# A change to a kernel

A Trainium2 kernel in Tile. Each change is traced through the code before it is run; then its result is given, and at the end why.

## The inputs

From the reference program:

~~~python
D_MODEL = 2048
BATCH = 1
SEQ = 256
DEPTH = 1
DEC_BATCH = 8
DEC_SEQ = 1
PAST_LEN = 2048
PAGE_SIZE = 128
N_BRANCH = 3
BRANCH_WIDTH = D_MODEL // 2
SGU_GROUPS = 8
SGU_CHUNK = 128
SGU_GROUP_WIDTH = BRANCH_WIDTH // SGU_GROUPS
HG_HEADS = 8
HG_DK = BRANCH_WIDTH // HG_HEADS
HG_DV = BRANCH_WIDTH // HG_HEADS
GLA_HEADS = 4
GLA_DK_TOTAL = BRANCH_WIDTH // 2
GLA_DK = GLA_DK_TOTAL // GLA_HEADS
GLA_DV = BRANCH_WIDTH // GLA_HEADS
GLA_RANK = 16
GLA_TAU = 16.0
D_FF = 4 * D_MODEL
REC_CHUNK = 64
EPS = 1e-6
IN_SPLITS = (2 * BRANCH_WIDTH, BRANCH_WIDTH, BRANCH_WIDTH, BRANCH_WIDTH, BRANCH_WIDTH, GLA_DK_TOTAL, GLA_DK_TOTAL, BRANCH_WIDTH, BRANCH_WIDTH, GLA_RANK, N_BRANCH * D_MODEL)
IN_WIDTH = sum(IN_SPLITS)
kernel_name = 'hybrid_sgu_hgrn2_gla_decoder_step'
_drawn_inputs = setup_inputs
def setup_inputs(seed: int = 0) -> dict:
    key = jax.random.key(seed)
    ks = jax.random.split(key, 32)
    def nrm(k, shape, scale):
        return jax.random.normal(k, shape, jnp.float32) * scale
    def gain(k, shape):
        return 1.0 + 0.1 * jax.random.normal(k, shape, jnp.float32)
    return {
        'x_prompt': nrm(ks[0], (BATCH, SEQ, D_MODEL), 1.0),
        'x_sample': nrm(ks[1], (DEC_BATCH, DEC_SEQ, D_MODEL), 1.0),
        'state_hgrn': nrm(ks[2], (DEPTH, DEC_BATCH, HG_HEADS, HG_DK, HG_DV), 0.5),
        'state_gla': nrm(ks[3], (DEPTH, DEC_BATCH, GLA_HEADS, GLA_DK, GLA_DV), 0.5),
        'c_prompt': nrm(ks[4], (BATCH, D_MODEL), 1.0),
        'c_sample': nrm(ks[5], (DEC_BATCH, D_MODEL), 1.0),
        'w_ada': nrm(ks[6], (DEPTH, D_MODEL, 6 * D_MODEL), 0.5 * D_MODEL ** -0.5),
        'b_ada': nrm(ks[7], (DEPTH, 6 * D_MODEL), 0.01),
        'g_pre_mix': gain(ks[8], (DEPTH, D_MODEL)),
        'g_post_mix': gain(ks[9], (DEPTH, D_MODEL)),
        'g_pre_mlp': gain(ks[10], (DEPTH, D_MODEL)),
        'g_post_mlp': gain(ks[11], (DEPTH, D_MODEL)),
        'w_in': nrm(ks[12], (DEPTH, D_MODEL, IN_WIDTH), D_MODEL ** -0.5),
        'sgu_ln_g': gain(ks[13], (DEPTH, BRANCH_WIDTH)),
        'sgu_ln_b': nrm(ks[14], (DEPTH, BRANCH_WIDTH), 0.01),
        'sgu_w_s': nrm(ks[15], (DEPTH, SGU_GROUPS, SGU_CHUNK, SGU_CHUNK), SGU_CHUNK ** -0.5),
        'sgu_b_s': gain(ks[16], (DEPTH, SGU_GROUPS, SGU_CHUNK)),
        'hg_lb': nrm(ks[17], (DEPTH, BRANCH_WIDTH), 1.0),
        'hg_norm_g': gain(ks[18], (DEPTH, HG_DV)),
        'gla_w_up': nrm(ks[19], (DEPTH, GLA_RANK, GLA_DK_TOTAL), GLA_RANK ** -0.5),
        'gla_b_up': nrm(ks[20], (DEPTH, GLA_DK_TOTAL), 0.1),
        'gla_norm_g': gain(ks[21], (DEPTH, GLA_DV)),
        'w_branch': nrm(ks[22], (DEPTH, N_BRANCH, BRANCH_WIDTH, D_MODEL), BRANCH_WIDTH ** -0.5),
        'w_out': nrm(ks[23], (DEPTH, D_MODEL, D_MODEL), D_MODEL ** -0.5),
        'w_mlp_up': nrm(ks[24], (DEPTH, D_MODEL, D_FF), D_MODEL ** -0.5),
        'w_mlp_down': nrm(ks[25], (DEPTH, D_FF, D_MODEL), D_FF ** -0.5),
    }
def setup_inputs(seed=0):
    import zlib
    import numpy as np
    out = dict(_drawn_inputs(seed))
    spreads = {}
    factors = {'sgu_ln_b': 5.788, 'sgu_b_s': 2.796, 'hg_norm_g': 3.735, 'gla_norm_g': 3.447}
    for name, (base, spread) in spreads.items():
        noise = np.random.default_rng([zlib.crc32(name.encode()), seed]).standard_normal(out[name].shape)
        drawn = base * np.exp(spread * noise) if base else spread * noise
        out[name] = __import__('jax').numpy.asarray(drawn.astype(out[name].dtype))
    for name, factor in factors.items():
        out[name] = (out[name] * factor).astype(out[name].dtype)
    return out
~~~

## The kernel

This version passes the check below. Parts that the changes do not touch are left out, as marked.

~~~python
from contextlib import ExitStack
import concourse.bass as bass
import concourse.tile as tile
from concourse import mybir
from concourse._compat import with_exitstack
F32 = mybir.dt.float32
F32R = mybir.dt.float32r
I32 = mybir.dt.int32
AF = mybir.ActivationFunctionType
ALU = mybir.AluOpType
PSUM = bass.MemoryType.PSUM
DRAM = bass.MemoryType.DRAM
P = 128
D = 2048
KT = D // P
NP = 256
NS = 8
NT = NP + NS
NC = 1 + NS
BW = 1024
FF = 8192
EPS = 1e-6
GLA_TAU = 16.0
GLA_SCALE = 128.0 ** -0.5
LEVELS = (16, 8, 4, 2, 1)
KC = 4
CW = 256
RAW_BUFS = 4
ADA_RAW = 2
SPLIT_BUFS = 6
NBLK = 28
CHUNKS = (2, 2, 4, 4, 4)
LOAD_AT = (
    (),
    (0, 0, 1, 1, 2, 2, 3, 4),
    (7, 7, 8, 8, 9, 9, 10, 10, 11, 11, 12, 12, 12, 13, 13, 13),
    (16, 17, 18, 19, 20, 21, 22, 23, 25, 26, 26, 27, 28, 29, 29, 30),
    (33, 34, 35, 36, 37, 38, 39, 40, 42, 43, 43, 44, 45, 46, 46, 47),
)
RATES = ((1.8, 0.5), (1.6, 0.5), (1.25, 0.5), (1.0, 0.5))
ST_BUFS = 4
VB_BUFS = 2
N_PRE = 6
PRE_AT = (2, 3, 4)
ADA_BATCH = (4, 8)
ADA_LEAD = 3
PAIRED = 72
LOAD_AHEAD = 5
SPLIT_AHEAD = 2
N_BRANCH = 3
READY = object()
SLOT_WAIT = 4
HELD_OWED = 1.0
LEVELS_HELD = 3
FETCHED = 3
AGE = 2
ADA_LAND = 4
FETCH = 256
FETCH_AT = 105
FETCH_MAX = 176
LEVEL_N = 128
QUIET = 6
TURN_OUT = 2
TURN_IN = 2
TURN_RATE = 0.35
@with_exitstack
def hybrid_step_kernel(
    ctx: ExitStack,
    tc: tile.TileContext,
    x_prompt, x_sample, state_hgrn, state_gla, c_prompt, c_sample, w_ada, b_ada,
    g_pre_mix, g_post_mix, g_pre_mlp, g_post_mlp, w_in, sgu_ln_g, sgu_ln_b, sgu_w_s,
    sgu_b_s, hg_lb, hg_norm_g, gla_w_up, gla_b_up, gla_norm_g, w_branch, w_out,
    w_mlp_up, w_mlp_down, consts, masks,
    y_prompt, y_sample, hgrn_prompt, gla_prompt, hgrn_sample, gla_sample, sgu_v_sample,
):
    nc = tc.nc
    V, S = nc.vector, nc.scalar
    class Products:
        def __init__(self):
            self.n, self.short = 0, {}
        def matmul(self, out, w, x, **kw):
            self.n += 4 if w.dtype == F32 else 2
            return nc.tensor.matmul(out, w, x, **kw)
        def transpose(self, *a):
            self.n += 2
            return nc.tensor.transpose(*a)
        def spread(self, n):
            c, at = divmod(self.n - FETCH_AT, FETCH)
            a = min(n, FETCH - at)
            return {c: self.short.get(c, 0) + a, c + 1: n - a}
        def room(self, n):
            return max(self.spread(n).values()) <= FETCH_MAX
    T = Products()
    cp = ctx.enter_context(tc.tile_pool(name="cp", bufs=1))
    blkp = ctx.enter_context(tc.tile_pool(name="blkp", bufs=NBLK))
    rawp = ctx.enter_context(tc.tile_pool(name="rawp", bufs=RAW_BUFS))
    splp = ctx.enter_context(tc.tile_pool(name="splp", bufs=SPLIT_BUFS))
    tp = ctx.enter_context(tc.tile_pool(name="tp", bufs=2))
    dp = ctx.enter_context(tc.tile_pool(name="dp", bufs=1, space=DRAM))
    pmm = ctx.enter_context(tc.tile_pool(name="pmm", bufs=2, space=PSUM))
    psm = ctx.enter_context(tc.tile_pool(name="psm", bufs=3, space=PSUM))
    pada = ctx.enter_context(tc.tile_pool(name="pada", bufs=1, space=PSUM))
    uid = [0]
    def nm(s):
        uid[0] += 1
        return f"{s}_{uid[0]}"
    def blk(shape=None, dt=F32):
        shape = shape or [P, 4, NT]
        return blkp.tile(shape, dt, tag="b", name=nm("b"))
    def sm(shape=None):
        return psm.tile(shape or [P, 512], F32, tag="sm", name=nm("sm"))
    def tmp(shape, tag, bufs=2):
        return tp.tile(shape, F32, tag=tag, name=nm(tag), bufs=bufs)
    def const(shape, name, dt=F32):
        return cp.tile(shape, dt, tag=name, name=name)
    def mul(o, a, b):
        V.tensor_tensor(o, a, b, op=ALU.mult)
    def add(o, a, b):
        V.tensor_tensor(o, a, b, op=ALU.add)
    def sub(o, a, b):
        V.tensor_tensor(o, a, b, op=ALU.subtract)
    def split(src, hi, lo):
        S.copy(hi, src)
        sub(lo, src, hi.bitcast(F32))
    def apart(v):
        return v.rearrange("p n (r c) -> p n r c", r=2)
    def by_two(v):
# ... lines 128 to 146 left out
    xt = [[blk([P, 1024]) for _ in range(2)] for _ in range(2)]
# ... lines 148 to 199 left out
    def rstd_small(ms, scale, out):
# ... lines 201 to 207 left out
        for _ in range(3):
# ... lines 209 to 216 left out
        S.activation(out, ms, AF.Sqrt, scale=scale, bias=eps)
# ... lines 218 to 268 left out
    def x_transposed(k, ps=None):
# ... lines 270 to 273 left out
        if k % 4 == 0:
            S.copy(dst, ps)
# ... lines 276 to 281 left out
    def ada_am(acc, n):
        am = tmp([P, 512], "gt")
        S.copy(am[:, 0:n], acc[:, 0:n])
# ... lines 285 to 290 left out
    class Rounds:
        def __init__(self):
            self.todo, self.ws, self.done, self.at = [], [], None, 0
            self.pace, self.batch, self.gap = 5, 1, 0
        def load(self, place=None):
            r, k = self.todo.pop(0)
            ws = []
            for i in range(2):
                if place or self.ws:
                    w = blk([P, 1024])
                else:
                    w = rawp.tile([P, 1024], F32, tag="araw", name=nm("araw"), bufs=ADA_RAW)
                c0 = r * D + i * 1024
                nc.sync.dma_start(w, w_ada[0, k * P:(k + 1) * P, c0:c0 + 1024])
                ws.append(w)
            self.ws.append((r, k, ws))
            self.at = now[0]
        def full(self):
            if not self.ws:
                return False
            left = sum(1 for t in self.todo if t[0] == self.ws[0][0])
            return len(self.ws) >= self.batch or left == 0
        def due(self):
            if self.ws:
                return self.full() and now[0] >= self.at + ADA_LAND
            return self.done is not None and not self.todo and now[0] >= self.at + 2 * ADA_LAND
        def tick(self):
            if self.todo and not self.full() and now[0] >= self.at + (self.gap or self.pace):
                self.load()
        def steps(self, n=None):
            if self.done:
                r, am = self.done
                self.done = None
                rows = ada_rows(am, 512)
                ch = slice(r * KT, (r + 1) * KT)
                add(
                    mod[:, ch, :].rearrange("p (j i) c -> p i j c", i=4),
                    rows[:, :, :, 0:NC],
                    badaT[:, ch].rearrange("p (j i) -> p i j", i=4).unsqueeze(3).to_broadcast([P, 4, 4, NC]),
                )
            n = len(self.ws) if n is None else n
            for r, k, ws in self.ws[:n]:
                if k == 0:
                    self.acc = pada.tile([P, 512], F32, tag="ada", name=nm("ada"))
                for j in range(4):
                    T.matmul(self.acc[32 * j:32 * j + 32, :], cT[:, k, :], ws[j // 2][:, j % 2 * 512:j % 2 * 512 + 512], start=k == 0, stop=k == KT - 1)
                if k == KT - 1:
                    self.done = r, ada_am(self.acc, 512)
            del self.ws[:n]
        def drain(self):
            while self.todo or self.ws or self.done:
                if self.todo and not self.full():
                    self.load()
# ... lines 344 to 346 left out
    now = [0]
    class Queue:
        def __init__(self):
            self.g, self.owed, self.held = [], 0.0, None
        def step(self):
            self.held = None
            try:
                c = next(self.g[0])
                if c is READY:
                    t = now[0]
                    self.held = lambda: now[0] > t
# ... lines 358 to 361 left out
            except StopIteration:
                self.g.pop(0)
# ... lines 364 to 371 left out
        def drain(self, gen=None):
            while self.g and (gen is None or gen in self.g):
                if self.held is not None and not self.held():
                    now[0] += 1
# ... lines 376 to 382 left out
    def run(gen):
        for _ in gen:
# ... lines 385 to 415 left out
    def load_due():
        while to_load and to_load[0][0] <= step[0]:
            _, part, b = to_load.pop(0)
            part.load(b)
    class First:
# ... lines 421 to 424 left out
        def load(self, b):
            queue = nc.gpsimd if self.k0 else nc.sync
            w = blk([P, self.kn, 2, self.n * P])
            w1 = w_ada[0, :, 0:2 * D].rearrange("k (r c) -> k r c", r=2)
            for i in range(self.kn):
                k = b * self.kn + i
                queue.dma_start(w[:, i], w1[k * P:(k + 1) * P, :, self.k0 * P:(self.k0 + self.n) * P])
            self.w[b] = w.rearrange("p k r c -> p k (r c)")
            self.at[b] = step[0]
        def steps(self, b):
            w = self.w.pop(b)
# ... lines 436 to 441 left out
        def rows(self):
            k0, n = self.k0, self.n
            rows = ada_rows(self.am, n * 64)
# ... lines 445 to 447 left out
            for i in range(ni):
                add(
                    both.rearrange("p r (j i) c -> p i r j c", i=ni)[:, i],
                    rows[:, i, :, 0:NC].rearrange("p (r j) c -> p r j c", r=2),
# ... lines 452 to 467 left out
        def paced(self):
# ... lines 469 to 477 left out
            yield from self.rows()
# ... lines 479 to 515 left out
    class Stream:
# ... lines 517 to 519 left out
        def load(self, i):
            w, k, n, c0, width = self.items[i]
            if i < PAIRED and n == 4:
                assert self.items[i + 1][1:4] == (k, n, c0 + width)
                self.raw[i], self.raw[i + 1] = [], []
                spare = i % 6 == 4 and i < PAIRED - 20
                for h in range(2):
                    if spare:
                        t = rawp.tile([P, 2, 2 * width], F32, tag="araw", name=nm("araw"), bufs=ADA_RAW)
                    else:
                        t = rawp.tile([P, 2, 2 * width], F32, tag="raw", name=nm("raw"))
                    r0 = (k + 2 * h) * P
                    nc.sync.dma_start(t, w[r0:r0 + 2 * P, c0:c0 + 2 * width].rearrange("(k p) c -> p k c", p=P))
                    self.raw[i].append(t[:, :, 0:width])
                    self.raw[i + 1].append(t[:, :, width:2 * width])
                return
            if n == 2 and i % 3 == 2:
                t = rawp.tile([P, n, width], F32, tag="araw", name=nm("araw"), bufs=ADA_RAW)
            else:
                t = rawp.tile([P, n, width], F32, tag="raw", name=nm("raw"))
            for h in range(2) if i == 0 else [None]:
                a, b = (0, n) if h is None else (h * n // 2, (h + 1) * n // 2)
                nc.sync.dma_start(t[:, a:b, :], w[(k + a) * P:(k + b) * P, c0:c0 + width].rearrange("(k p) c -> p k c", p=P))
            self.raw[i] = [t[:, 0:n // 2, :], t[:, n // 2:n, :]]
        def half_hi(self, i):
# ... lines 545 to 547 left out
            raw = self.raw[i].pop(0)
            self.last = [S.copy(hi, raw).ins, None]
# ... lines 550 to 559 left out
        def ahead(self, n=SPLIT_AHEAD):
# ... lines 561 to 564 left out
            for i in range(self.at, min(self.at + n + 1, end)):
                if i not in self.parts or i in self.raw:
                    if i not in self.raw:
                        self.load(i)
# ... lines 569 to 572 left out
            for i in range(self.at + SPLIT_AHEAD + 1, min(last + 1, end)):
                if i not in self.raw:
                    self.load(i)
        def next(self, n=SPLIT_AHEAD):
            self.ahead(n)
            self.at += 1
            return self.items[self.at - 1], self.parts.pop(self.at - 1)
# ... lines 580 to 609 left out
    def slot():
        lv = [x for x in levels if x[0] + AGE <= now[0]][:2]
        sv = [x for x in samples if x[0] + AGE <= now[0]]
        late = max([now[0] - x[0] for x in lv] + [0]) >= AGE + SLOT_WAIT + 3
        while lv and not T.room(LEVEL_N * len(lv) + 16 * len(sv)) and (len(lv) == 2 or not late):
            lv.pop()
# ... lines 616 to 619 left out
        if lv:
            pl = sm([P, 2, 8, 32])
            for i, (_, lhs, rhs, _) in enumerate(lv):
# ... lines 623 to 627 left out
        if sv:
# ... lines 629 to 631 left out
            for h in range(4):
                for i, (_, _, b, sts) in enumerate(sv):
# ... lines 634 to 636 left out
        for i, (_, _, _, put) in enumerate(lv):
            put(pl[:, i])
# ... lines 639 to 643 left out
    later, narrow = [], [-QUIET, True]
    def background():
        if levels or samples:
            narrow[0] = now[0]
        if rounds.gap:
            rounds.batch = 1 if narrow[1] and now[0] < narrow[0] + QUIET else 2
        now[0] += 1
        while later and later[0][0] < now[0]:
            later.pop(0)[1]()
# ... lines 653 to 655 left out
        wait = max([now[0] + 1 - AGE - x[0] for x in levels + samples] + [0])
        if wait and any(x[1][0].i == 2 for x in samples):
            wait += 2
        if rounds.due() and (wait or now[0] >= rounds.at + rounds.pace * (rounds.batch if rounds.gap else 1)) or wait >= SLOT_WAIT:
# ... lines 660 to 681 left out
    rows_d = dp.tile([19, P, 1024], F32, tag="rows_d", name="rows_d")
    n_turned = [0]
    class Rows:
        def __init__(self, blks, of=None):
            self.blks, self.ts, self.rows, self.at = blks, {}, [], None
            self.of = of or (lambda b, r: b[:, :, r * P:(r + 1) * P].rearrange("p k (q f) -> p k q f", q=4))
            self.d0 = n_turned[0]
            n_turned[0] += len(blks)
        def half(self, i, r):
            if r == 0:
                self.ts[i] = blk([P, 1024])
            to = self.ts[i].rearrange("p (q r k f) -> p r k q f", q=4, r=2, k=4)
            V.transpose(to[:, r], self.of(self.blks[i], r))
        def out(self, i):
            nc.gpsimd.dma_start(rows_d[self.d0 + i], self.ts.pop(i))
        def back(self, i):
            t = blk([P, 1024])
            for q in range(4):
                nc.gpsimd.dma_start(
                    t[32 * q:32 * q + 32, :].rearrange("p (s c) -> p s c", s=4),
                    rows_d[self.d0 + i].rearrange("(s p) (q c) -> q p s c", s=4, q=4)[q],
                )
            self.rows.append(t.rearrange("p (s r k f) -> p r k s f", s=4, r=2, k=4))
            self.at = now[0]
        def gone(self):
            for i in range(len(self.blks)):
                for r in range(2):
                    self.half(i, r)
                    yield
                self.out(i)
            self.at = now[0]
        def come(self):
            yield lambda: now[0] >= self.at + TURN_OUT
            for i in range(len(self.blks)):
                self.back(i)
                yield
        def turned(self):
            yield from self.gone()
            yield from self.come()
        def there(self):
            return len(self.rows) == len(self.blks) and now[0] >= self.at + TURN_IN
    uT, vF = [blk(), blk()], [blk(), blk()]
    rows_a = Rows(vF)
    HQ, HF, HI = ([blk(), blk()] for _ in range(3))
# ... lines 726 to 751 left out
    def state_rows(G):
        yield from G.rows.turned()
        vs = yield from sample_rows(G.v)
        nc.gpsimd.dma_start(vs_d[G.i, 0:4 * G.dv // P * NS, :], vs)
        yield
        G.v = None
    def sample_rows(blks):
        n = len(blks)
        rows = srow.rearrange("p k b -> p (k b)")[:, 64:64 + 4 * n * NS].rearrange("p (b k) -> p k b", k=4 * n)
        for i, b in enumerate(blks):
            V.tensor_copy(rows[:, 4 * i:4 * i + 4, :], b[:, :, NP:NT])
# ... lines 763 to 765 left out
        vs = tmp([32 * n, P], "sqs", 1)
        S.copy(vs, ps[64:64 + 32 * n])
        return vs
    srow = const([P, 16, NS], "srow")
    nc.gpsimd.memset(srow, 0.0)
    def mixer_a():
        _, lng, lnb, bsb = consts_a
        lng, lnb = (v.rearrange("p g n -> p (g n)") for v in (lng, lnb))
        vr, vtk = rows_a.rows, []
        wsT = blk([P, 8, P])
        w00 = tmp([P, 8], "w00", 1)
        for gg in range(2):
            mul(
                wsT[:, 4 * gg:4 * gg + 4, :].rearrange("p k (s f) -> p k s f", s=4),
                rows_w.rows[0][:, gg],
# ... lines 781 to 784 left out
        vs = tmp([P, 8, NS], "vsa", 1)
        w8 = tmp([P, 8, NS], "vsb", 1)
        r8 = tmp([P, NS], "vsr", 1)
        for i in range(2):
            V.tensor_copy(vs[:, 4 * i:4 * i + 4, :], vF[i][:, :, NP:NT])
        V.tensor_copy(w8, vs)
# ... lines 791 to 795 left out
        def stats(c):
            st = tmp([P, 2, 6], "bst", 1)
            for i, v in enumerate(half_rows(c)):
                V.bn_stats(st[:, i, :], v)
            V.bn_aggr(ag[:, c, :], st)
# ... lines 801 to 804 left out
        sub(vs, vs, r8.unsqueeze(1).to_broadcast([P, 8, NS]))
        mul(w8, vs, vs)
# ... lines 807 to 826 left out
        rows = rows_done()
        for _ in range(4):
            yield next(rows)
# ... lines 830 to 835 left out
        yield from rows
        mul(vs, vs, r8.unsqueeze(1).to_broadcast([P, 8, NS]))
        mul(vs, vs, lngT.unsqueeze(2).to_broadcast([P, 8, NS]))
        add(vs, vs, lnbT.unsqueeze(2).to_broadcast([P, 8, NS]))
        V.tensor_copy(srow[:, 0:8, :].rearrange("p k b -> p (k b)").rearrange("p (b k) -> p k b", k=8), vs)
# ... lines 841 to 846 left out
        S.copy(so, ps[0:64])
        nc.gpsimd.dma_start(sgu_v_sample[0].rearrange("b o (k p) -> (b o k) p", p=P), so)
        ys = tmp([P, 8, NS], "vsb", 1)
        mul(ys, vs, w00.unsqueeze(2).to_broadcast([P, 8, NS]))
# ... lines 851 to 875 left out
    for b in range(8):
        first.load(b)
    for i in (0, 1, 2):
        stream[0].load(i)
# ... lines 880 to 897 left out
    rows = first.rows()
    half_lo = stream[0].half_hi(0)
    next(rows)
# ... lines 901 to 913 left out
    after = []
    k0 = 0
    for ci, n in enumerate(CHUNKS):
# ... lines 917 to 921 left out
        for gi in range(ng):
            if ci or gi:
                accs = [new_acc() for _ in range(gn)]
            todo = begin[gi * gn:gi * gn + gn]
            def evict(acc):
                c0, dst, fn = todo.pop(0)
# ... lines 928 to 930 left out
                elif todo:
                    S.copy(dst, z)
# ... lines 933 to 949 left out
            while after:
                dst, fn = after.pop(0)
                S.activation(dst, dst, fn)
            if final:
                if gi in (6, 12, 18):
                    rounds.steps()
                if gi in (0, 2, 6, 8, 12, 14, 18):
                    rounds.load()
                if gi == 0:
                    rows_w = Rows(consts_a[0:1], lambda b, r: b[:, 4 * r:4 * r + 4, :].rearrange("p k (q f) -> p k q f", q=4))
# ... lines 960 to 963 left out
                if gi == 4:
                    rows_w.back(0)
# ... lines 966 to 969 left out
                if gi in (11, 13):
                    rows_a.back((gi - 11) // 2)
                now[0] += 1
                if gi >= 12:
                    bg.pump(1.0)
            if ci == len(CHUNKS) - 2 and gi >= 11:
# ... lines 976 to 978 left out
                elif gi % 2 == 0:
                    const_a(srcs_a.pop(0))
# ... lines 981 to 989 left out
        S.activation(a, a, AF.Exp, scale=-1.0)
        yield 1.6
        S.activation(a, a, AF.Ln, bias=1.0)
# ... lines 993 to 1032 left out
    def gla_group():
# ... lines 1034 to 1040 left out
        for s in range(2):
            z = zin(6144 + s * CW)
            S.copy(pair(G.q, s), z)
# ... lines 1044 to 1047 left out
        S.copy(lr[0:16], z[0:16, 0, :])
        for s in range(4):
            z = zin(7168 + s * CW)
            S.copy(pair(G.v[s // 2], s % 2), z)
# ... lines 1052 to 1063 left out
    def samples_r(G):
# ... lines 1065 to 1074 left out
        def fetch(b, h):
            st = tmp([P, nh, dv], "st", ST_BUFS)
            nc.gpsimd.dma_start(st, G.s_in(b, h, nh))
            ahead.append((st, now[0]))
        def values(b, h):
# ... lines 1080 to 1082 left out
            vals.append((v.rearrange("p (h j) v -> p h (j v)", h=nh), now[0]))
# ... lines 1084 to 1090 left out
        for n, (b, h0) in enumerate(steps):
            if n + 2 < len(steps):
                yield lambda: len(sts) + sum(len(x[3]) for x in samples) <= ST_BUFS - 3
# ... lines 1094 to 1096 left out
            yield lambda: now[0] >= max(ahead[0][1] + FETCHED, vals[0][1] + FETCHED - 1)
            st, v = ahead.pop(0)[0], vals.pop(0)[0]
            with tc.issue_after(stream[0].last[0]), tc.issue_after(stream[0].last[1]):
                for i in range(nh):
                    S.activation(st[:, i, :], st[:, i, :], AF.Copy, scale=fs[:, h0 + i, b:b + 1])
                for i in range(nh):
                    V.scalar_tensor_tensor(st[:, i, :], v[:, i, :], k[:, h0 + i, NP + b:NP + b + 1], st[:, i, :], ALU.mult, ALU.add)
            nc.gpsimd.dma_start(G.s_out(b, h0, nh), st)
            sts.append(st)
            if h0 + nh == 4:
                samples.append((now[0], (G, qm, os_), b, sts))
# ... lines 1108 to 1114 left out
        S.activation(os_, os_, AF.Copy, scale=rr)
        G.os = os_
        yield
    def mixer_r(G):
# ... lines 1119 to 1123 left out
        yield G.rows.there
        vb = G.rows.rows
# ... lines 1126 to 1137 left out
        def level(li, lhs, rhs):
            def put(ps):
                V.copy_predicated(a32, msk[:, li:li + 1, :].to_broadcast([P, 8, 32]), ps)
            levels.append((now[0], lhs, rhs, put))
        level(5, k, q)
        for li, m in enumerate(LEVELS):
# ... lines 1144 to 1155 left out
            else:
                sub(es, cv[:, :, :, 1:2], cv[:, :, :, 0:1])
                S.activation(es, es, AF.Exp)
                S.copy(ef, v4(k, 2)[:, :, :, 0:1])
# ... lines 1160 to 1164 left out
        for b in range(4):
            r = slice(32 * b, 32 * b + 32)
            S.copy(att[r, :, r], a32[r])
        yield
        for m in (32, 64):
# ... lines 1170 to 1189 left out
            for b in range(n):
                hf, r = 2 * m * b // P, 2 * m * b % P
                S.copy(by_half[r:r + m, :, hf, r + m:r + 2 * m], ps[m * b:m * b + m, :, m * b:m * b + m])
# ... lines 1193 to 1205 left out
        kd_rows = Rows([kd])
# ... lines 1207 to 1212 left out
        S.copy(attx, ps)
# ... lines 1214 to 1218 left out
        ot = [blk([P, 2, 512]) for _ in range(nj)]
        def at(hf, h):
            return ot[h // nh][:, hf, (h % nh) * dv:(h % nh + 1) * dv]
        for hf in range(2):
            for h0 in range(0, 4, nh):
# ... lines 1224 to 1232 left out
                S.copy(ot[h0 // nh][:, hf, :].rearrange("p (h v) -> p h v", h=nh), ps)
# ... lines 1234 to 1238 left out
        for hf in range(2):
            put = S.copy if hf else V.tensor_copy
            put(kt[:, hf, :].rearrange("p (k s f) -> p k s f", k=4, s=4), kd_rows.rows[0][:, hf])
# ... lines 1242 to 1249 left out
        out = Rows(ot, lambda b, r: b[:, r, :].rearrange("p (k q f) -> p k q f", k=4, q=4))
# ... lines 1251 to 1265 left out
        o = [blk() for _ in range(nj)]
        for a, rows in enumerate(out.rows):
            for hf in range(2):
                put = S.copy if hf else V.tensor_copy
                for j in range(nj):
                    put(
                        o[j][:, nh * a:nh * a + nh, hf * P:(hf + 1) * P].rearrange("p h (s f) -> p h s f", s=4),
                        rows[:, hf].rearrange("p (h j) s f -> p j h s f", j=nj)[:, j],
# ... lines 1274 to 1286 left out
    def start_mixer(G):
        G.rows = Rows(G.v)
# ... lines 1289 to 1338 left out
        bg.drain(gen_a)
        return yparts(uT)
    def parts_b(gates):
        for i in range(2):
            finish(i)
            o = Gs[i].o[0]
            V.scalar_tensor_tensor(o, o, hgnT, gates[i], ALU.mult, ALU.mult)
        return yparts([Gs[0].o[0], Gs[1].o[0]])
    def parts_c(gates):
        finish(2)
        h, l = [], []
        for j, o in enumerate(Gs[2].o):
            for hd in range(4):
                g = gates[hd // 2][:, 2 * (hd % 2) + j, :]
                V.scalar_tensor_tensor(o[:, hd, :], o[:, hd, :], glanT[:, j:j + 1], g, ALU.mult, ALU.mult)
            a, b = blk(dt=F32R), blk(dt=F32R)
            split_tokens(o, a, b)
            h.append(a)
            l.append(b)
            bg.owed -= 0.8
        return (lambda k: moving(h[k % 2][:, k // 2, :])), (lambda k: moving(l[k % 2][:, k // 2, :]))
    rate[:] = RATES[1]
    branch(0, parts_a)
    gates_b = gate_tiles(5120)
    narrow[1] = False
    branch(1, lambda: parts_b(gates_b))
    rate[:] = RATES[2]
    rounds.pace, rounds.batch, rounds.gap = 4, 4, 0
    gates_c = gate_tiles(8192)
    rate[:] = RATES[3]
    branch(2, lambda: parts_c(gates_c))
    order.__exit__(None, None, None)
    G1 = const([P, KT, NC], "G1")
    mul(G1, mod[:, 2 * KT:3 * KT, :], gpostT.unsqueeze(2).to_broadcast([P, KT, NC]))
    x1 = [[blk([P, 1024]) for _ in range(2)] for _ in range(2)]
    for t in range(2):
        for hf in range(2):
            nc.gpsimd.dma_start(x1[t][hf], x_prompt[0, t * P:(t + 1) * P, hf * 1024:(hf + 1) * 1024])
    sqacc = tmp([P, NT], "a32", 1)
    gs = tmp([P, KT, NS], "gs", 1)
    def gated(m, src, Gv):
        k = 2 * m
        sq = tmp([P, 2, NT], "vt")
        g = tmp([P, 2, NT], "gt")
        if m < 7:
            S.activation(sq, src, AF.Square)
        else:
            S.activation(sq[:, 0, :], src[:, 0, :], AF.Square)
        V.tensor_scalar(g[:, 1, 0:NP], src[:, 1, 0:NP], Gv[:, k + 1, 0:1], None, ALU.mult)
        if m == 7:
            S.activation(sq[:, 1, :], src[:, 1, :], AF.Square)
        S.activation(g[:, 0, 0:NP], src[:, 0, 0:NP], AF.Copy, scale=Gv[:, k, 0:1])
        if m == 0:
            add(sqacc, sq[:, 0, :], sq[:, 1, :])
        else:
            add(sqacc, sqacc, sq[:, 0, :])
            add(sqacc, sqacc, sq[:, 1, :])
        mul(gs[:, k:k + 2, :], src[:, :, NP:NT], Gv[:, k:k + 2, 1:NC])
        return g
    def in_rows(rows, t, m):
        c0 = (m % 4) * CW
        return rows[t][m // 4][:, c0:c0 + CW].rearrange("p (m f) -> p m f", m=2)
    def products(m, t, g, pt):
        V.scalar_tensor_tensor(g[:, 1, 0:CW].rearrange("p (m f) -> p m f", m=2), in_rows(x1, t, m), 1.0, pt[:, t], ALU.mult, ALU.mult,
                               accum_out=sums[:, 0, t, m - 2:m - 1])
    def squares(m, t, g, pt):
        S.activation(g[:, 0, 0:CW].rearrange("p (m f) -> p m f", m=2), pt[:, t], AF.Square, accum_out=sums[:, 1, t, m - 2:m - 1])
    def put_rows(m, pt, rows):
        S.copy(in_rows(rows, 0, m), pt[:, 0])
        V.tensor_copy(in_rows(rows, 1, m), pt[:, 1])
    def block_rows(m, g):
        pt = to_tokens(g)
        for t in range(2):
            products(m, t, g, pt)
        put_rows(m, pt, og)
        for t in range(2):
            squares(m, t, g, pt)
    class Pairs:
        def __init__(self, rows, then):
            self.rows, self.then = rows, then
# ... lines 1419 to 1442 stand in the diff
            junk = tmp([P, 512], "gt")
            y = og[t][b // 2][:, w]
            V.scalar_tensor_tensor(junk, x1[t][b // 2][:, w], 1.0, y, ALU.mult, ALU.mult, accum_out=sums[:, 0, t, b:b + 1])
            S.activation(tmp([P, 512], "vt"), y, AF.Square, accum_out=sums[:, 1, t, b:b + 1])
    def norms(meanwhile):
        ps = sm([P, 2 + NS])
        for t in range(2):
            T.matmul(ps[:, t:t + 1], sqacc[:, t * P:(t + 1) * P], ones[:, 0:1], start=True, stop=True)
        T.matmul(ps[:, 2:2 + NS], ones, sqacc[:, NP:NT], start=True, stop=True)
        meanwhile()
        r = tmp([P, 2 + NS], "nr", 1)
        rstd_sqrt(ps, 1.0 / D, r)
        return r
    order = tc.manual_schedule(engines={mybir.EngineType.PE})
    order.__enter__()
    og = [[blk([P, 1024]) for _ in range(2)] for _ in range(2)]
    mH, mL = tiles(mh), tiles(ml)
    sums = tmp([P, 2, 2, NS], "fs")
    pairs = Pairs(og, block_sums)
    pre = Rounds()
    pre.todo = [(5, k) for k in range(KT)]
    for m in range(8):
# ... lines 1465 to 1475 stand in the diff
    rounds.drain()
    rounds = pre
    A2 = A1
    V.scalar_tensor_tensor(A2, mod[:, 4 * KT:5 * KT, :], 1.0, gpre2T.unsqueeze(2).to_broadcast([P, KT, NC]), ALU.add, ALU.mult)
    B2 = mod[:, 3 * KT:4 * KT, :]
    order.__exit__(None, None, None)
    order = tc.manual_schedule(engines={mybir.EngineType.PE, mybir.EngineType.DVE, mybir.EngineType.Activation})
    order.__enter__()
    Q = nc.gpsimd
    rounds.steps(2)
    g = gated(7, z, G1)
    sp = tmp([P, 2, KT, NS], "os2", 1)
    Q.tensor_tensor(sp[:, 0], gs, xsT, op=ALU.mult)
    Q.tensor_tensor(sp[:, 1], gs, gs, op=ALU.mult)
    def rest_of_split():
        stream[0].half_at = None
        stream[0].ahead()
    r1 = norms(rest_of_split)
    rs = tmp([P, 2, 2 + NS], "rr", 1)
    Q.tensor_tensor(rs[:, 0], r1, r1, op=ALU.add)
    Q.tensor_tensor(rs[:, 1], r1, r1, op=ALU.mult)
    pt = new_acc()
    for t in range(2):
        for i in range(2):
            T.transpose(pt[:, t, i * P:(i + 1) * P], g[:, i, t * P:(t + 1) * P], ident)
    pt = pt[:, :, 0:CW].rearrange("p t (m f) -> p t m f", m=2)
    rounds.steps(1)
    ps = sm([P, 2, KT, NS])
    T.matmul(ps.rearrange("p s k b -> p (s k b)"), ones, sp.rearrange("p s k b -> p (s k b)"), start=True, stop=True)
    for t in range(2):
        squares(7, t, g, pt)
    for t in (0, 1):
        products(7, t, g, pt)
    both = xx3[:, 0:2]
    V.reduce_sum(both[:, :, 2:2 + NS], ps.rearrange("p s k b -> p s b k"), axis=mybir.AxisListType.X)
    V.reduce_sum(both[:, :, 0:2], sums[:, :, :, 0:6], axis=mybir.AxisListType.X)
    rounds.steps(3)
    d1 = tmp([P, 2, P], "vt")
    for t in range(2):
        S.activation(d1[:, t, :], ident, AF.Copy, scale=r1[:, t:t + 1])
    for t in range(2):
        S.copy(in_rows(og, t, 7), pt[:, t])
    xa = tmp([P, KT, NS], "xsn", 1)
    Q.tensor_tensor(gs, gs, r1[:, 2:2 + NS].unsqueeze(1).to_broadcast([P, KT, NS]), op=ALU.mult)
    Q.tensor_tensor(xsT, xsT, gs, op=ALU.add)
    Q.tensor_tensor(xa, xsT, A2[:, :, 1:NC], op=ALU.mult)
    mul(both, both, rs)
    q = tmp([P, 2 + NS], "fs")
    V.reduce_sum(q, xx3.rearrange("p s c -> p c s"), axis=mybir.AxisListType.X)
    V.tensor_scalar(q, q, 0.0, None, ALU.max)
    r2 = tmp([P, 2 + NS], "rr0", 1)
    rstd_sqrt(q, 1.0 / D, r2)
    dg = tmp([P, 4, P], "gt")
    for t in range(2):
        V.tensor_scalar(dg[:, t, :], ident, r2[:, t:t + 1], None, ALU.mult)
        S.activation(dg[:, 2 + t, :], d1[:, t, :], AF.Copy, scale=r2[:, t:t + 1])
    Q.tensor_tensor(xa, xa, r2[:, 2:2 + NS].unsqueeze(1).to_broadcast([P, KT, NS]), op=ALU.mult)
    Q.tensor_tensor(xa, xa, B2[:, :, 1:NC], op=ALU.add)
    h2h, h2l = [blk(dt=F32R) for _ in range(4)], [blk(dt=F32R) for _ in range(4)]
    def residual(q):
        cs = slice(q % 2 * 512, q % 2 * 512 + 512)
        for t in range(2):
            x = x1[t][q // 2][:, cs]
            V.scalar_tensor_tensor(x, og[t][q // 2][:, cs], r1[:, t:t + 1], x, ALU.mult, ALU.add)
    def quad(q):
        hs, ls = (apart(h[q])[:, :, :, NP // 2:NT // 2] for h in (h2h, h2l))
        xq = by_two(xa[:, 4 * q:4 * q + 4, :])
        Q.tensor_copy(hs, xq)
        Q.tensor_tensor(ls, xq, hs.bitcast(F32), op=ALU.subtract)
        for i2 in range(2):
            if q > 0:
                ps = sm([P, 2, NP])
            vt = tmp([P, 2, NT], "vt")
            for i in range(2):
                c0 = q % 2 * 512 + (2 * i2 + i) * P
                if q == 0:
                    pk = sm([P, NP])
                else:
                    pk = ps[:, i, :]
                for t in range(2):
# ... lines 1556 to 1608 left out
    y2 = [blk() for _ in range(4)]
    yt = None
    def down(f, ah, al):
        for m in range(8):
# ... lines 1613 to 1616 left out
            if f == 0:
                S.copy(dst, z)
            else:
                add(dst, dst, z)
            if f == NFB - 1:
                g = gated(m, dst, G2)
                later.append((now[0], lambda m=m, g=g: put_rows(m, to_tokens(g), yt) if m > 3 else pairs.put(m, g)))
# ... lines 1624 to 1628 left out
    for f in range(NFB):
        nxt = up(f + 1) if f + 1 < NFB else None
        if f == NFB - 1:
            rounds.drain()
            mul(G2, mod[:, 5 * KT:6 * KT, :], gpost2T.unsqueeze(2).to_broadcast([P, KT, NC]))
            yt = [[blk([P, 1024]) for _ in range(2)] for _ in range(2)]
            pairs = Pairs(yt, lambda b, w: None)
# ... lines 1636 to 1638 left out
    while later:
        later.pop(0)[1]()
# ... lines 1641 to 1644 left out
    def piece(rows, t, hf, c0):
        return rows[t][hf][:, c0:c0 + 512]
    ah, al = last
    weights = [stream[0].next()[1] for _ in range(2)]
# ... lines 1649 to 1688 left out
    for t in range(2):
        S.copy(yt[t][1][:, c7], pt[:, t])
# ... lines 1691 to 1693 left out
    def put(eng, t, hf, c0):
        eng.dma_start(y_prompt[0, t * P:(t + 1) * P, hf * 1024 + c0:hf * 1024 + c0 + 512], piece(yt, t, hf, c0))
    def by_vector(t, hf, c0):
        y = piece(yt, t, hf, c0)
        V.scalar_tensor_tensor(y, y, r3[:, t:t + 1], piece(x1, t, hf, c0), ALU.mult, ALU.add)
        put(nc.sync, t, hf, c0)
    def by_products(p):
        T.matmul(sums_pe[p], dg[:, p[0], :], piece(yt, *p), start=False, stop=True, skip_group_check=True)
        S.copy(piece(yt, *p), sums_pe[p])
# ... lines 1703 to 1714 left out
    put(nc.sync, *by_pe[0])
    by_vector(0, 1, 512)
    put(nc.sync, *by_pe[1])
# ... lines 1718 to 1721 left out
    put(nc.scalar, *p2)
# ... lines 1723 to 1762 left out
~~~

## The check

Each version is built for the chip and then run in the instruction-level simulator with its race detector on. The run must end, and the outputs must be finite and agree with the reference within bounds. A version can fail by a data race, a semaphore race, a deadlock, NaN or inf, wrong values, a read of memory that it has not written, or a refusal by the build. The simulator fills memory that was never written with NaN and refuses most reads of bytes that still belong to an earlier tile. Tile gives a tile its slot at its first write; tiles of one tag take their slots in the order in which the code first writes them, while other ready work may be reordered; a deadlock over slots is found when the kernel is built.

## Change 1, to the kernel above

~~~diff
--- before.py
+++ after.py
@@ -1419,24 +1419,34 @@
         def put(self, m, g):
             i = m % 2
             if i == 0:
-                self.r = Rows([None])
-                self.r.ts[0] = blk([P, 1024])
-            to = self.r.ts[0].rearrange("p (q r k f) -> p r k q f", q=4, r=2, k=4)
+                self.ts = [tmp([P, 512], "st", ST_BUFS) for _ in range(2)]
             for t in range(2):
-                V.transpose(to[:, t, 2 * i:2 * i + 2], g[:, :, t * P:(t + 1) * P].rearrange("p k (q f) -> p k q f", q=4))
+                to = self.ts[t].rearrange("p (q k f) -> p k q f", q=4, k=4)
+                V.transpose(to[:, 2 * i:2 * i + 2], g[:, :, t * P:(t + 1) * P].rearrange("p k (q f) -> p k q f", q=4))
             if i:
-                self.r.out(0)
-                self.soon(self.back, m // 2, self.r)
+                d = rows_d[n_turned[0]].rearrange("p (r c) -> r p c", r=2)
+                n_turned[0] += 1
+                for t in range(2):
+                    nc.gpsimd.dma_start(d[t], self.ts[t])
+                self.soon(self.back, m // 2, d)
         def soon(self, f, *a):
             later.append((now[0] + 1, lambda: f(*a)))
             later.sort(key=lambda x: x[0])
-        def back(self, b, r):
-            r.back(0)
-            self.soon(self.natural, b, r.rows.pop())
-        def natural(self, b, v):
+        def back(self, b, d):
+            vs = []
+            for t in range(2):
+                v = tmp([P, 512], "st", ST_BUFS)
+                for q in range(4):
+                    nc.gpsimd.dma_start(
+                        v[32 * q:32 * q + 32, :].rearrange("p (s c) -> p s c", s=4),
+                        d[t].rearrange("(s p) (q c) -> q p s c", s=4, q=4)[q],
+                    )
+                vs.append(v.rearrange("p (s k f) -> p k s f", s=4, k=4))
+            self.soon(self.natural, b, vs)
+        def natural(self, b, vs):
             w = slice(b % 2 * 512, b % 2 * 512 + 512)
             for t in range(2):
-                (V.tensor_copy if t else S.copy)(self.rows[t][b // 2][:, w].rearrange("p (k s f) -> p k s f", k=4, s=4), v[:, t])
+                (V.tensor_copy if t else S.copy)(self.rows[t][b // 2][:, w].rearrange("p (k s f) -> p k s f", k=4, s=4), vs[t])
             self.then(b, w)
     def block_sums(b, w):
         for t in range(2):
@@ -1465,11 +1475,11 @@
         if m in PRE_AT:
             n = N_PRE // len(PRE_AT)
             for _ in range(n):
-                pre.load(bool(pre.ws))
+                pre.load(True)
         z = linear(w_out[0], 0, KT, m * CW, CW, mH, mL)
         if m < 7:
             g = gated(m, z, G1)
-            later.append((now[0], lambda m=m, g=g: block_rows(m, g) if m > 3 else pairs.put(m, g)))
+            later.append((now[0], lambda m=m, g=g: block_rows(m, g) if m > 5 else pairs.put(m, g)))
         if m == 6:
             S.activation(tmp([P, 1], "srr", 1), sqacc[:, 0:1], AF.Sqrt)
     assert not later
~~~

### Trace

1. The diff, hunk by hunk.
   - `Pairs.put` replaces one `blk([P, 1024])` by two `[P, 512]` tiles of tag "st" (`ST_BUFS` = 4). It takes one `rows_d` entry through `n_turned` and issues two `nc.gpsimd.dma_start` calls in place of `out(0)`.
   - `Pairs.back` reads `d[t]` into two more "st" tiles with four DMAs each, and `natural` takes a list `vs` in place of `v[:, t]`.
   - `pre.load(True)` puts all six prefetched weight pairs into tag "b"; before, the first pair went to "araw".
   - `m > 3` becomes `m > 5` in the `w_out` loop, so m = 4 and m = 5 leave `block_rows` and go through `pairs.put`. The `down` loop keeps `m > 3`.

2. Is the layout of the split tiles right? `ts[t]` is viewed as `(q k f)` with q = 4, k = 4, f = 32, so element (q, k, f) lies at 128q + 32k + f. `to[:, 2*i:2*i+2]` is [128, 2, 4, 32], which matches `g[:, :, t*P:(t+1)*P]` seen as `p k (q f)`. `d` is `rows_d[n]` seen as r, p, c with 512 columns each. `d[t].rearrange("(s p) (q c) -> q p s c", s=4, q=4)[q]` is [32, 4, 128], and it goes to partitions 32q..32q+31 seen as s = 4, c = 128. The result is read as `p (s k f) -> p k s f`, which is [128, 4, 4, 32], and `natural` writes it to a 512-column window seen as k, s, f. Old and new mappings agree for t = 0 and t = 1.

3. Can the "st" slots wait on each other? Each pair first writes `ts[0]`, `ts[1]` in the even put, then two `v` tiles in `back`, four in all. The `samples_r` tiles are `[P, nh, dv]` in the same tag, and those mixers precede this loop; a state tile ends with its `s_out` DMA and the sample products. For pair 0 the outward DMAs release the first two slots and `natural` releases the other two. Pair 1's transposes need slots whose readers depend only on pair 0. No tile waits on a later tile of its own tag, so no cycle appears.

4. Does DRAM ordering hold, and does `rows_d` still have room? The writes to `d[t]` and the reads of `d[t]` are both issued from GpSimd. The Trainium skill's DMA page says that a shared queue does not order a read after a write; the completion semaphore does. `rows_d` is a tile of the pool `dp`, so Tile records the write and the read on it and puts the wait in. The printed users of `n_turned` are `rows_a` 2, `rows_w` 1, `G.rows` over `G.v` (taken as 1, 1 and 2 from the outputs' `nj`), `kd_rows` 3 and `out` 1, 1 and 2. That makes 14. The pairs took 2 and 2, a sum of 18; now they take 3 and 2, a sum of 19. The last index is 18 against 19 entries, so it fits on the printed users. Other users among the left-out lines cannot be checked.

5. Does "b" still fit in 28 slots? Around this loop there are `x1` 4, `og` 4, `mh` and `ml` 4 each if they cover 16 blocks of 264 tokens at four per tile, and `pre` 6 × 2 = 12. That is 28, equal to `NBLK`. Before, `pre` held 10 in "b" and the pairs held up to 2. The pairs no longer take any. The `h2h`/`h2l` tiles come later, after `rounds.steps(2)`, `(1)` and `(3)` consume the six `pre` entries, so no later holder is needed to free an earlier one.

6. Does `assert not later` still hold? The put for m = 5 is queued after that block's `linear` and runs in m = 6. `back` and `natural` follow, each with a time one past its predecessor's `now`. Two `linear` calls, m = 6 and m = 7, remain. Whether `background` ticks often enough in them depends on left-out lines; 16 k-blocks per call, in groups of 4, suggest about four ticks each, and three stages fit. The m = 6 `block_rows` also runs within m = 7.

7. Which columns of `sums` are written now? `sums = tmp([P, 2, 2, NS], "fs")` is followed by no clear in the printed code. Writers:
   - `block_sums(b, w)` writes `sums[:, 0, t, b:b + 1]` and `sums[:, 1, t, b:b + 1]`, with b = m // 2.
   - `products` and `squares` write column `m - 2`.

   Before the change: pairs b = 0 and b = 1 fill columns 0 and 1; m = 4, 5, 6, 7 fill 2, 3, 4, 5. All six columns are written.
   After the change: pairs (0,1), (2,3) and (4,5) fill columns 0, 1 and 2. m = 6 through `block_rows` fills column 4. m = 7 through `squares(7, ...)` and `products(7, ...)` fills column 5. Column 3 belonged to m = 5, which no longer calls `products` or `squares`.

8. Is column 3 read? `V.reduce_sum(both[:, :, 0:2], sums[:, :, :, 0:6], axis=mybir.AxisListType.X)` takes columns 0 to 5 for both sums and both t. The access includes `sums[:, 0, 0, 3]`, `[:, 0, 1, 3]`, `[:, 1, 0, 3]` and `[:, 1, 1, 3]`, four floats per partition that nobody writes under this tile. Could a sibling cover them? Each `accum_out` is one column wide. The loop body from `for m in range(8):` to the end of the queueing is printed in full and has no memset, and no left-out line stands between it and the reduction. No coverage exists.

9. What do these bytes hold? `sums` takes a slot of tag "fs" at its first write. If an earlier tile used that slot, the four floats still belong to it; otherwise they are the fill NaN. In either case the reduction reads bytes that `sums` never received. Had the read been allowed, `both` would feed `q`, `r2` and the whole MLP.

10. Weighing: the layout, the "st" ring, the DRAM row count and the "b" count close on the printed lines, the latter two without slack. The hole in column 3 does not depend on scheduling, since no instruction writes it on any order. The build has no visible reason to refuse it, so the simulator should meet it at the `reduce_sum` over `0:6`, as a read of unwritten or foreign bytes, ahead of any NaN in an output. The forecast is a failure by that read.

Verdict before the run: it reads memory that it has not written, or goes out of bounds (chance of passing: 3 in 100).

### Result

The version read memory that it had not written, or went out of bounds.

~~~text
RuntimeError: Attempt to read data for sbuf tensor fs_2235_13622 (id: 1987) accessed memory that's potentially conflicting with
  - fs_1177_6988 (line 113, id: 1022)
~~~

## Trying a fix

Steps 7 to 9 found it: the refused read of fs_2235_13622 (id 1987) is `sums` column 3, whose bytes still belong to fs_1177_6988 (id 1022, line 113). Blocks 6 and 7 must take columns 3 and 4, and the reduction must stop at five.

~~~diff
--- before.py
+++ after.py
@@ -1401,7 +1401,7 @@
     def products(m, t, g, pt):
         V.scalar_tensor_tensor(g[:, 1, 0:CW].rearrange("p (m f) -> p m f", m=2), in_rows(x1, t, m), 1.0, pt[:, t], ALU.mult, ALU.mult,
-                               accum_out=sums[:, 0, t, m - 2:m - 1])
+                               accum_out=sums[:, 0, t, m - 3:m - 2])
     def squares(m, t, g, pt):
-        S.activation(g[:, 0, 0:CW].rearrange("p (m f) -> p m f", m=2), pt[:, t], AF.Square, accum_out=sums[:, 1, t, m - 2:m - 1])
+        S.activation(g[:, 0, 0:CW].rearrange("p (m f) -> p m f", m=2), pt[:, t], AF.Square, accum_out=sums[:, 1, t, m - 3:m - 2])
     def put_rows(m, pt, rows):
         S.copy(in_rows(rows, 0, m), pt[:, 0])
@@ -1519,5 +1519,5 @@
     both = xx3[:, 0:2]
     V.reduce_sum(both[:, :, 2:2 + NS], ps.rearrange("p s k b -> p s b k"), axis=mybir.AxisListType.X)
-    V.reduce_sum(both[:, :, 0:2], sums[:, :, :, 0:6], axis=mybir.AxisListType.X)
+    V.reduce_sum(both[:, :, 0:2], sums[:, :, :, 0:5], axis=mybir.AxisListType.X)
     rounds.steps(3)
     d1 = tmp([P, 2, P], "vt")
~~~

Three pairs write columns 0 to 2, and `m - 3` gives blocks 6 and 7 columns 3 and 4, so `0:5` reads exactly the five written columns for both sums and both t. No tile, slot or instruction is added, and the build already passed. What remains is a fault hidden behind the refused read, in the later turned rows or the MLP, or a left-out caller of `products` or `squares`. Both look unlikely. Chance of passing: 92 in 100.

The patched version passed the check.

The run confirms that the patch cures the fault, by changing columns alone; it was not run on a chip. Nothing of the change is given up: block 5 stays with the pairs. The cause's "must take columns 3 and 4" is too strong: clearing column 3 and keeping `m - 2` and `0:6` would also give each column read a value. That the refused read touched column 3 is inferred from the code, not named by the message.

## Why change 1 failed

The rule comes from the code: each column that `reduce_sum` reads must have received a value, since `sums` is never cleared. Before the change, `m > 3` protected these lines: the pairs stopped at column 1 and `m - 2` began at 2. A chip would be harmed too (not run): the reduction would add stale bytes into `both`, and from there into `q` and `r2`.

The trace in hindsight. The forecast was right. Steps 7 and 8 decided it, with the columns listed before and after and the reduction over `0:6`. Step 9 left open foreign bytes or NaN; the message settles it as another "fs" tile's bytes. Steps 4, 5 and 6 rested on left-out lines: the count of 19 `rows_d` entries on guessed sizes of `G.v` and `ot`, the 28 "b" tiles on assumed sizes of `mh` and `ml` and without any "b" tiles that `rounds` may still hold before `rounds.drain()`, and "about four ticks each" on the pacing of `background`. The build gave a program, so no slot deadlock was found and `assert not later` held. The patched version keeps the "st" tiles and the third turned pair, and its pass bears out the layout of step 2 and that `rows_d` has room; it does not prove the counts themselves.

To carry over. When a change alters which code writes the parts of one tile, for example by moving blocks between two paths with different index formulas, list the parts that are now written and compare them with the range that a later instruction reads.
